# A change to a kernel

A Trainium2 kernel in raw Bass. Each change is traced through the code before it is run; then its result is given, and at the end why.

## The inputs

From the reference program:

~~~python
D_MODEL = 1024
BATCH = 1
SEQ = 256
DEPTH = 2
CHUNK = 64
Q_BLOCK = 128
EPS = 1e-6
N_MOD = 6
MLA_HEADS = 8
MLA_NOPE = 64
MLA_ROPE = 32
MLA_V = 64
Q_LORA = 256
KV_LORA = 128
ROPE_BASE = 10000.0
SB_HEADS = 8
SB_HEAD_DIM = 64
MLA_WIDTH = MLA_HEADS * MLA_V
SB_WIDTH = SB_HEADS * SB_HEAD_DIM
MIX_WIDTH = MLA_WIDTH + SB_WIDTH
IN_COLS = Q_LORA + KV_LORA + MLA_ROPE + 3 * SB_WIDTH
SPLIT_POINTS = (Q_LORA, Q_LORA + KV_LORA, Q_LORA + KV_LORA + MLA_ROPE,
                Q_LORA + KV_LORA + MLA_ROPE + SB_WIDTH,
                Q_LORA + KV_LORA + MLA_ROPE + 2 * SB_WIDTH)
D_FF = 2560
N_EXPERTS = 8
TOP_K = 2
D_FF_EXPERT = 3584
N_DENSE = (DEPTH + 1) // 2
N_MOE = DEPTH // 2
kernel_name = 'hymba_mla_stickbreaking_moe_adaln_chunk_causal'
_drawn_inputs = setup_inputs
def setup_inputs(seed: int = 0) -> dict:
    key = jax.random.key(seed)
    ks = jax.random.split(key, 24)
    f32 = jnp.float32
    def nrm(k, shape, scale):
        return jax.random.normal(k, shape, f32) * scale
    def gain(k, shape):
        return 1.0 + 0.1 * jax.random.normal(k, shape, f32)
    offset = jax.random.randint(ks[2], (BATCH, 1), 0, 64) * CHUNK
    positions = (offset + jnp.arange(SEQ, dtype=jnp.int32)[None, :]).astype(jnp.int32)
    return {
        'x': nrm(ks[0], (BATCH, SEQ, D_MODEL), 1.0),
        'c': nrm(ks[1], (BATCH, D_MODEL), 1.0),
        'positions': positions,
        'w_ada': nrm(ks[3], (DEPTH, D_MODEL, N_MOD * D_MODEL), 0.5 * D_MODEL ** -0.5),
        'b_ada': nrm(ks[4], (DEPTH, N_MOD * D_MODEL), 0.02),
        'g_mix': gain(ks[5], (DEPTH, D_MODEL)),
        'g_ffn': gain(ks[6], (DEPTH, D_MODEL)),
        'w_in': nrm(ks[7], (DEPTH, D_MODEL, IN_COLS), D_MODEL ** -0.5),
        'g_q_lat': gain(ks[8], (DEPTH, Q_LORA)),
        'w_uq': nrm(ks[9], (DEPTH, Q_LORA, MLA_HEADS * (MLA_NOPE + MLA_ROPE)), Q_LORA ** -0.5),
        'g_kv_lat': gain(ks[10], (DEPTH, KV_LORA)),
        'w_ukv': nrm(ks[11], (DEPTH, KV_LORA, MLA_HEADS * (MLA_NOPE + MLA_V)), KV_LORA ** -0.5),
        'g_grp_mla': gain(ks[12], (DEPTH, MLA_WIDTH)),
        'g_grp_sb': gain(ks[13], (DEPTH, SB_WIDTH)),
        'w_out': nrm(ks[14], (DEPTH, MIX_WIDTH, D_MODEL), MIX_WIDTH ** -0.5),
        'w_ff_gate': nrm(ks[15], (N_DENSE, D_MODEL, D_FF), D_MODEL ** -0.5),
        'w_ff_up': nrm(ks[16], (N_DENSE, D_MODEL, D_FF), D_MODEL ** -0.5),
        'w_ff_down': nrm(ks[17], (N_DENSE, D_FF, D_MODEL), D_FF ** -0.5),
        'w_router': nrm(ks[18], (N_MOE, D_MODEL, N_EXPERTS), D_MODEL ** -0.5),
        'b_router': nrm(ks[19], (N_MOE, N_EXPERTS), 0.01),
        'w_ex_gate': nrm(ks[20], (N_MOE, N_EXPERTS, D_MODEL, D_FF_EXPERT), D_MODEL ** -0.5),
        'w_ex_up': nrm(ks[21], (N_MOE, N_EXPERTS, D_MODEL, D_FF_EXPERT), D_MODEL ** -0.5),
        'w_ex_down': nrm(ks[22], (N_MOE, N_EXPERTS, D_FF_EXPERT, D_MODEL), D_FF_EXPERT ** -0.5),
        'g_final': gain(ks[23], (D_MODEL,)),
    }
def setup_inputs(seed=0):
    import zlib
    import numpy as np
    out = dict(_drawn_inputs(seed))
    spreads = {}
    factors = {'g_q_lat': 3.918, 'b_router': 7.861}
    for name, (base, spread) in spreads.items():
        noise = np.random.default_rng([zlib.crc32(name.encode()), seed]).standard_normal(out[name].shape)
        drawn = base * np.exp(spread * noise) if base else spread * noise
        out[name] = __import__('jax').numpy.asarray(drawn.astype(out[name].dtype))
    for name, factor in factors.items():
        out[name] = (out[name] * factor).astype(out[name].dtype)
    return out
~~~

## The kernel

This version passes the check below. Parts that the changes do not touch are left out, as marked.

~~~python
import math
from contextlib import ExitStack
from itertools import islice
import numpy as np
import concourse.bass as bass
from concourse import mybir
ALU = mybir.AluOpType
ACT = mybir.ActivationFunctionType
AX = mybir.AxisListType
F32 = mybir.dt.float32
F32R = mybir.dt.float32r
I32 = mybir.dt.int32
U32 = mybir.dt.uint32
P = 128
# ... lines 15 to 21 left out
HALF = 64
# ... lines 23 to 29 left out
def trunk_kernel(nc, x_in, c_in, positions, w_ada, b_ada, g_mix, g_ffn, w_in, g_q_lat, w_uq, g_kv_lat,
                 w_ukv, g_grp_mla, g_grp_sb, w_out, w_ff_gate, w_ff_up, w_ff_down, w_router, b_router,
                 w_ex_gate, w_ex_up, w_ex_down, g_final, out):
    L, D, _ = w_ada.shape
    T = x_in.shape[1]
    G = T // P
    KD = D // P
# ... lines 37 to 46 left out
    FC, EC = FF // 512, FE // 512
# ... lines 48 to 56 left out
        use = "pool" if (l, c) in POOL_SUMS else "dve"
# ... lines 58 to 171 left out
    TOGETHER = [tuple(range(c, min(c + 2, EC))) for c in range(0, EC, 2)]
# ... lines 173 to 176 left out
        for s, cs in enumerate(TOGETHER):
# ... lines 178 to 201 left out
    def by_row_pairs(v):
        return v.rearrange("p (a q k) -> p a k q", a=2, k=2)
    def in_blocks(v):
        return v.rearrange("p (a k q) -> p a k q", a=2, k=2)
    with ExitStack() as ctx:
        def sb(name, shape, dt=F32, where=None):
            return (where or ctx).enter_context(nc.sbuf_tensor(name, shape, dt))
        def sem(name):
            return ctx.enter_context(nc.semaphore(name))
        bank = [ctx.enter_context(nc.psum_tensor(f"bank{i}", [P, 512], F32)) for i in range(8)]
        lows = ExitStack()
        raw_low = sb("raw_low", [P, RAW, UNIT], F32R, where=lows)
        lows.close()
        raw = sb("raw", [P, RAW, UNIT])
        w_hi = sb("w_hi", [P, SPLIT, UNIT], F32R)
        landing = ExitStack()
        w_raw = sb("w_raw", [P, SPLIT, UNIT], where=landing)
        landing.close()
        w_lo = sb("w_lo", [P, SPLIT, UNIT], F32R)
        unused = ExitStack()
        pool_sum = sb("pool_sum", [P, 8, 512], where=unused)
        unused.close()
        fifth_hi = sb("fifth_hi", [P, UNIT], F32R)
        fifth_in = ExitStack()
        fifth_raw = sb("fifth_raw", [P, UNIT], where=fifth_in)
        fifth_in.close()
        fifth_lo = sb("fifth_lo", [P, UNIT], F32R)
        x = sb("x", [P, G, D])
        y = sb("y", [P, G, D])
# ... lines 231 to 236 stand in the diff
        early = ExitStack()
        q_t = sb("q_t", [QW, H, T], where=early)
        k_t = sb("k_t", [QW, H, T], where=early)
        early.close()
        late = ExitStack()
        more_hi = sb("more_hi", [P, UNIT], F32R, where=late)
        more_in = ExitStack()
        more_raw = sb("more_raw", [P, UNIT], where=more_in)
        more_in.close()
        more_lo = sb("more_lo", [P, UNIT], F32R, where=late)
        late.close()
        h_hi = sb("h_hi", [P, KD, T], F32R)
# ... lines 249 to 254 stand in the diff
        chunked = sb("chunked", [P, T])
        shift = sb("shift", [P, P], F32R)
        slot_no = sb("slot_no", [P, P])
        cols1 = sb("cols1", [P, P])
        cols2 = sb("cols2", [P, 32])
        mod = sb("mod", [P, L, 2, 2, KD])
        modt = sb("modt", [P, 2, KD])
# ... lines 262 to 265 left out
        summed = ExitStack()
        g_low = sb("g_low", [P, 2, 512], F32R, where=summed)
        u_low = sb("u_low", [P, 2, 512], F32R, where=summed)
        summed.close()
        ring_sum = sb("ring_sum", [P, 2, 512])
        final_gain = sb("final_gain", [P, D])
        wr = sb("wr", [P, KD, E])
# ... lines 273 to 304 left out
        hfn = sb("hfn", [P, KD, T], where=norm_only)
        norm_only.close()
        ff_sum = sb("ff_sum", [P, 6, 512], where=ffn)
        ffn.close()
        moe = ExitStack()
        general = ExitStack()
        acc = sb("acc", [P, G, D], where=general)
        general.close()
        second = ExitStack()
        second_ahead = sb("second_ahead", [P, UNIT], where=second)
        second.close()
        second_below = ExitStack()
        second_low = sb("second_low", [P, UNIT], F32R, where=second_below)
        second_below.close()
        routed = ExitStack()
        ys_hi = sb("ys_hi", [P, D], F32R, where=routed)
        ys_lo = sb("ys_lo", [P, D], F32R, where=routed)
        routed.close()
        hfm = sb("hfm", [P, KD, T], where=moe)
        e_act = sb("e_act", [P, 2, 512], where=moe)
# ... lines 325 to 331 stand in the diff
        first_ahead = sb("first_ahead", [P, UNIT], where=first)
        first.close()
        first_below = ExitStack()
        first_low = sb("first_low", [P, UNIT], F32R, where=first_below)
        first_below.close()
        scattered = ExitStack()
        gated_row = sb("gated_row", [P, 4, 512], where=scattered)
# ... lines 339 to 346 stand in the diff
        topf = sb("topf", [P, G, 8], where=moe)
        hot = sb("hot", [P, G, 2, E], where=moe)
        tw = sb("tw", [P, G, 4], where=moe)
        chosen = sb("chosen", [P, G, E], where=moe)
        comb = sb("comb", [P, G, E], where=moe)
        place = sb("place", [P, 2 * E + 1, COLS], where=moe)
        order_i = sb("order_i", [P, E], I32, where=moe)
        now = sb("now", [P, 4], where=moe)
        now_s = sb("now_s", [P, 4], where=moe)
        w_slot = sb("w_slot", [P, 2], where=moe)
        w_before = sb("w_before", [P, G], where=moe)
        full = sb("full", [P, 1], where=moe)
        full_i = sb("full_i", [P, 1], I32, where=moe)
        moe.close()
        pre = ExitStack()
# ... lines 362 to 387 left out
        cs_ready = sem("cs_ready"); w_done = sem("w_done"); stick_done = sem("stick_done"); pv_done = sem("pv_done")
# ... lines 389 to 399 left out
        place_done = sem("place_done"); order_ready = sem("order_ready"); shift_ready = sem("shift_ready")
        gate_kept = sem("gate_kept"); up_kept = sem("up_kept"); gate_added = sem("gate_added"); up_added = sem("up_added"); fsilu = sem("fsilu")
        fact_done = sem("fact_done"); f_tp = sem("f_tp"); fhi_done = sem("fhi_done"); flo_done = sem("flo_done")
# ... lines 403 to 405 left out
        hgs_ready = sem("hgs_ready"); hgs_high = sem("hgs_high"); hgs_done = sem("hgs_done")
# ... lines 407 to 437 left out
        def pair_in(n):
            if n in ahead_no:
                return ahead_in[ahead_no.index(n)], 16
            i, turn = place_of(n) % PAIR_RING, place_of(n) // PAIR_RING
# ... lines 442 to 447 stand in the diff
                return ff_sum[:, i, :]
            return pool_sum[:, i, :] if i < 8 else final_gain[:, (i - 8) * 512:(i - 7) * 512]
# ... lines 450 to 560 left out
        def _(pool):
# ... lines 562 to 604 left out
            for i in range(2):
                half = slice(i * RH, (i + 1) * RH)
# ... lines 607 to 609 left out
            pool.tensor_copy(shift[:, 0:HALF], ident[:, HALF:P]).then_inc(shift_ready, 1)
            pool.tensor_scalar(shift[:, HALF:P], ident[:, HALF:P], 0.0, None, ALU.mult).then_inc(shift_ready, 1)
            pool.wait_ge(cols_done, 1)
            for j, n in enumerate(units_of["pool"]):
# ... lines 614 to 616 left out
                for k in range(4):
# ... lines 618 to 620 left out
                    else:
                        done = 8 * i + 4 * half + k
                        pool.wait_ge(pool_sums, done)
                        pool.tensor_scalar(pool_sum[:, 5, :], w[:, k, :], ck, None, ALU.mult).then_inc(pool_terms, 1)
# ... lines 625 to 630 stand in the diff
            def link(ins):
                ins.then_inc(act_own, 1)
                own[0] += 1
                act_e.wait_ge(act_own, own[0])
            def hi(s):
# ... lines 636 to 640 left out
                act_e.activation(w_hi[:, s % SPLIT, 0:words], raw[:, n % RAW, 0:words], ACT.Copy).then_inc(hi_done, 1)
# ... lines 642 to 663 left out
            def evacuate(m, dst, gain, shift, ks=KD):
                for k in range(ks):
# ... lines 666 to 668 left out
                    if shift is None:
                        act_e.activation(dst[:, k, :], src, ACT.Copy, scale=gain(k)).then_inc(hf_done, 1)
                    else:
                        act_e.activation(dst[:, k, :], src, ACT.Identity, bias=shift(k), scale=gain(k)).then_inc(hf_done, 1)
            def hi_of(src, dst, landed, raw_at, used_at):
                act_e.wait_ge(landed, raw_at)
                act_e.wait_ge(split_used, used_at)
                act_e.activation(dst, src, ACT.Copy).then_inc(hi_done, 1)
# ... lines 677 to 682 left out
            act_e.activation(rows2[0:8, :], rows2[0:8, :], ACT.Silu).then_inc(c_silu, 1)
# ... lines 684 to 692 left out
            for l in range(L):
# ... lines 694 to 697 left out
                if l == 0:
# ... lines 699 to 704 left out
                    for j in range(2, 4):
                        act_e.activation(hf[:, 2 * j:2 * j + 2, :], bank[j][:, :].rearrange("p (k t) -> p k t", t=T),
                                         ACT.Copy).then_inc(late_rows, 1)
# ... lines 708 to 739 left out
                for g in range(G):
                    act_e.activation(lat[:, g, :], bank[g][:, 0:LAT], ACT.Copy).then_inc(lat_done, 1)
# ... lines 742 to 751 left out
                for g in range(G):
                    act_e.activation(v_sb[:, g, :], bank[2 + g][:, :], ACT.Copy).then_inc(vsb_done, 1)
# ... lines 754 to 756 left out
                for b in range(3):
                    col = 8 + 2 * l + b if b < 2 else 12 + l
                    src = bank[0][:, b * T:(b + 1) * T] if b < 2 else bank[1][:, 0:T]
                    act_e.activation(lat_t[:, b, :], src, ACT.Copy, scale=cols2[:, col:col + 1]).then_inc(latt_done, 1)
# ... lines 761 to 763 left out
                for g in range(G):
                    bq = 2 if g == 0 else 0
                    act_e.activation(q_tok[:, g, 0:5, :], bank[bq][:, 0:5 * QW].rearrange("p (h c) -> p h c", c=QW),
                                     ACT.Copy, scale=float(QW) ** -0.5).then_inc(qtok_done, 1)
                    act_e.activation(q_tok[:, g, 5:8, :], bank[bq + 1][:, 0:3 * QW].rearrange("p (h c) -> p h c", c=QW),
                                     ACT.Copy, scale=float(QW) ** -0.5).then_inc(qtok_done, 1)
# ... lines 770 to 774 left out
                for i in range(2):
                    kv = bank[2 + i][:, :].rearrange("p (h c) -> p h c", c=P)
                    act_e.activation(k_tok[:, 0, 4 * i:4 * i + 4, 0:HD], kv[:, :, 0:HD], ACT.Copy).then_inc(kv_act, 1)
                    act_e.activation(v_mla[:, 0, i * 256:(i + 1) * 256].rearrange("p (h c) -> p h c", c=HD),
                                     kv[:, :, HD:P], ACT.Copy).then_inc(kv_act, 1)
# ... lines 780 to 783 left out
                for i in range(0, 8, 2):
                    act_e.wait_ge(qk_tp, 8 * l + i + 1)
                    dst = (q_t if i < 4 else k_t)[:, 2 * (i % 4):2 * (i % 4) + 2, :]
                    act_e.activation(dst, bank[(4 + i) % 8][0:QW, :].rearrange("p (h t) -> p h t", t=T),
                                     ACT.Copy).then_inc(qt_act, 1)
                hi(s); s += 1
                for i in range(6 + 2):
                    if i < 6:
# ... lines 792 to 794 left out
                        if i >= 4:
                            act_e.wait_ge(cs_ready, t - 1)
# ... lines 797 to 849 left out
                if l == 0:
                    for j, (kind, c, half) in enumerate(ff_order):
                        if j >= FF_FIRST:
                            hi(s); s += 1
                        if (kind, half) == ("up", 1):
# ... lines 855 to 857 left out
                            for i in range(2):
                                act_e.activation(act[:, 2 * i:2 * i + 2, :], bank[i][:, :].rearrange("p (k t) -> p k t", t=T),
                                                 ACT.Silu).then_inc(silu_done, 1)
            def modulated_rows(of):
                for j in of:
# ... lines 863 to 865 left out
                    act_e.activation(y[:, g, half * 512:(half + 1) * 512], bank[i][:, :], ACT.Copy).then_inc(ym_done, 1)
# ... lines 867 to 874 left out
            def wide_rows(n):
                used((n, "L", "down", FINAL, 1))
                for i in range(2):
                    act_e.activation(ye_hi[:, i * 512:(i + 1) * 512], bank[4 + i][:, :], ACT.Copy,
                                     scale=w_slot[:, 0:1]).then_inc(yel_done, 1)
            def narrow_rows(n):
                used((n, "S", "down", FINAL, 1))
                for i in range(2):
                    act_e.activation(ys_hi[:, i * 512:(i + 1) * 512], bank[6 + i][:, :], ACT.Copy,
                                     scale=w_slot[:, 1:2]).then_inc(yes_done, 1)
            def evacuate_l(n, half):
                act_e.wait_ge(hgl_ready, n * 2 + (half + 1))
                act_e.activation(hg_hi[:, 4 * half:4 * half + 4, :],
                                 bank[1 if n > 0 else 6 + half][:, :].rearrange("p (k t) -> p k t", t=P),
# ... lines 889 to 896 stand in the diff
                act_e.activation(w_slot[:, i:i + 1], bank[6 + i][:, T:T + 1], ACT.Copy).then_inc(done, 1)
# ... lines 898 to 905 stand in the diff
                    act_e.wait_ge(f_tp, p * len(TOGETHER) + s)
                    act_e.activation(in_blocks(e_act[:, a, :]), by_row_pairs(bank[a][:, :]), ACT.Silu).then_inc(esilu, 1)
                def high_l(s, a):
                    act_e.wait_ge(e_tp, p * EC + (TOGETHER[s][a] + 1))
                    act_e.activation(e_hi[:, 4 * a:4 * a + 4, :],
                                     bank[turned_l(p, s, a)][:, :].rearrange("p (k t) -> p k t", t=P),
                                     ACT.Copy).then_inc(ehi_done, 1)
                def keep_gate(s, a):
                    used((p, "S", "gate", s, 2 * len(TOGETHER[s]) - 1))
                    act_e.activation(g_low[:, a, :], bank[a][:, :], ACT.Copy).then_inc(gate_kept, 1)
                def keep_up(q, s, a):
                    used((q, "S", "up", s, 2 * len(TOGETHER[s]) - 1))
# ... lines 918 to 924 stand in the diff
                        pair_hi_of(number[u])
                    mine, m = q == p, len(TOGETHER[s])
# ... lines 927 to 985 left out
            for i in range(2):
                act_e.wait_ge(row_gated, i + 1)
                act_e.activation(ye_hi[:, i * 512:(i + 1) * 512], e_act[:, i, :], ACT.Copy).then_inc(yel_done, 1)
            act_e.wait_ge(place_done, 1)
            more = act_e.value_load(full_i[0:1, 0:1])
            for i in range(2):
                act_e.wait_ge(row_gated, 2 + i + 1)
                act_e.activation(ys_hi[:, i * 512:(i + 1) * 512], e_act[:, i, :], ACT.Copy).then_inc(yes_done, 1)
            def rest_rows():
                for i in range(2):
                    act_e.activation(ye_hi[:, i * 512:(i + 1) * 512], bank[4 + i][:, :], ACT.Copy).then_inc(x_ye, 1)
            def rest_of_expert(q):
                def used(u):
                    act_e.wait_ge(split_used, q * NU + (S0 + E * NU + at[u] + 1))
                def high_t(c):
                    act_e.wait_ge(x_tp, q * EC + (c + 1))
                    act_e.activation(e_hi[:, 0:4, :], bank[2][:, :].rearrange("p (k t) -> p k t", t=P),
                                     ACT.Copy).then_inc(x_ehi, 1)
                for j, u in enumerate(order):
# ... lines 1005 to 1008 left out
                    if u == ("gate", 0, 0):
                        for i in range(2):
                            act_e.wait_ge(x_hg_ready, q * 2 + (i + 1))
                            act_e.activation(hg_hi[:, 4 * i:4 * i + 4, :],
                                             bank[6 + i][:, :].rearrange("p (k t) -> p k t", t=P), ACT.Copy).then_inc(x_high, 1)
# ... lines 1014 to 1016 left out
                    if u == ("gate", 1, 0):
                        act_e.wait_ge(x_sw_tp, q + 1)
                        act_e.activation(sel_t[:, :], bank[3][:, 0:T], ACT.Copy).then_inc(x_sw, 1)
                    if (kind, half) == ("up", 1):
# ... lines 1021 to 1023 left out
                        act_e.activation(in_blocks(e_act[:, 0, :]), by_row_pairs(bank[0][:, :]), ACT.Silu).then_inc(x_silu, 1)
# ... lines 1025 to 1048 left out
        def _(dve):
# ... lines 1050 to 1054 left out
            def lo(s):
# ... lines 1056 to 1058 left out
                dve.tensor_tensor(w_lo[:, s % SPLIT, 0:words], raw[:, n % RAW, 0:words],
                                  w_hi[:, s % SPLIT, 0:words].bitcast(F32), ALU.subtract).then_inc(lo_done, 1)
# ... lines 1061 to 1069 left out
            def split_operand(m, src, parts=range(4)):
                for j in parts:
                    if j == 0:
                        for k in range(2):
# ... lines 1074 to 1076 left out
                            dve.tensor_tensor(h_lo[:, k, :], src[:, k, :], h_hi[:, k, :].bitcast(F32),
                                              ALU.subtract).then_inc(h_done, 1)
# ... lines 1079 to 1083 left out
                    dve.tensor_tensor(h_lo[:, part, :], src[:, part, :], h_hi[:, part, :].bitcast(F32),
                                      ALU.subtract).then_inc(h_done, 1)
# ... lines 1086 to 1110 left out
            def mod_shift(l, i, b, c0):
                p0 = l * 48 + 24 * i
                dve.tensor_tensor(mod[:, l, i, 0, :], bank[b][:, c0:c0 + KD], cols1[:, p0:p0 + KD], ALU.add).then_inc(mod_done, 1)
            def mod_gain(l, i, b, c0):
# ... lines 1115 to 1117 left out
                dve.scalar_tensor_tensor(out=mod[:, l, i, 1, :], in0=modt[:, i, :], scalar=1.0,
                                         in1=cols1[:, gcol:gcol + KD], op0=ALU.add, op1=ALU.mult).then_inc(mod_done, 1)
# ... lines 1120 to 1175 left out
            for l in range(L):
# ... lines 1177 to 1266 left out
                for i in range(6 + 2):
# ... lines 1268 to 1274 left out
                    if i >= 2:
                        j = i - 2
                        t = 6 * l + j
                        dve.wait_ge(cs_ready, t + 1)
                        dve.tensor_tensor(zm[:, j % 3, :], zm[:, j % 3, :], bank[1][:, :],
                                          ALU.subtract).then_inc(w_done, 1)
# ... lines 1281 to 1370 left out
                if l == 0:
# ... lines 1372 to 1376 left out
                    def gated_ff(c):
# ... lines 1378 to 1386 left out
                        dve.tensor_tensor(a_lo[:, c % 2, :, :], act[:, :, :], a_hi[:, c % 2, :, :].bitcast(F32),
                                          ALU.subtract).then_inc(a_done, 1)
# ... lines 1389 to 1403 left out
            def lo_of(src, hi, lo, hi_at):
                dve.wait_ge(hi_done, hi_at)
                dve.tensor_tensor(lo, src, hi.bitcast(F32), ALU.subtract).then_inc(lo_done, 1)
# ... lines 1407 to 1427 left out
            dve.tensor_tensor(tw[:, :, 0], top[:, :, 1], top[:, :, 0], ALU.subtract).then_inc(rd_done, 1)
# ... lines 1429 to 1460 left out
            def split_l(n, half):
                dve.wait_ge(hgl_high, n * 2 + (half + 1))
                part = slice(4 * half, 4 * half + 4)
                dve.tensor_tensor(hg_lo[:, part, :], bank[1 if n > 0 else 6 + half][:, :].rearrange("p (k t) -> p k t", t=P),
                                  hg_hi[:, part, :].bitcast(F32), ALU.subtract).then_inc(hgl_done, 1)
            def select(slot, done):
                for g in range(G):
                    dve.tensor_scalar(sel[:, g, :], slot_no[:, :], slot[:, g:g + 1], None, ALU.is_equal).then_inc(done, 1)
# ... lines 1469 to 1512 left out
            for i, cap in enumerate((P, HALF)):
# ... lines 1514 to 1518 left out
            link(dve.scalar_tensor_tensor(out=full[:, :], in0=place[:, E - 1, 5:6], scalar=float(P // HALF), in1=full[:, :],
                                          op0=ALU.mult, op1=ALU.max))
            dve.tensor_copy(full_i[:, :], full[:, :]).then_inc(place_done, 1)
            def wide_low_rows(n):
                for i in range(2):
                    c = slice(i * 512, (i + 1) * 512)
                    dve.wait_ge(yel_done, n * 2 + (i + 1))
                    dve.scalar_tensor_tensor(out=ye_lo[:, c], in0=bank[4 + i][:, :], scalar=w_slot[:, 0:1],
                                             in1=ye_hi[:, c].bitcast(F32), op0=ALU.mult, op1=ALU.subtract).then_inc(yll_done, 1)
            def narrow_low_rows(n):
                for i in range(2):
                    c = slice(i * 512, (i + 1) * 512)
                    dve.wait_ge(yes_done, n * 2 + (i + 1))
# ... lines 1532 to 1538 stand in the diff
                g, half = i // 2, i % 2
                cs = slice(half * 512, (half + 1) * 512)
                dve.wait_ge(sc_ready, n * 4 + 4)
                dve.tensor_tensor(gated_row[:, i, :], bank[4 + i][:, :], gate_f[:, cs], ALU.mult).then_inc(acc_done, 1)
            def sum_row(n, i):
                g, half = i // 2, i % 2
                cs = slice(half * 512, (half + 1) * 512)
                dve.wait_ge(acc_done, n * 4 + i + 1)
                dve.tensor_tensor(x[:, g, cs], x[:, g, cs], gated_row[:, i, :], ALU.add).then_inc(row_added, 1)
# ... lines 1548 to 1561 stand in the diff
                    dve.wait_ge(esilu, p * EC + (TOGETHER[s][a] + 1))
                    dve.wait_ge(split_used, S0 + number[p, "L", "up", s, 2 * m - 1] + 1)
                    dve.tensor_tensor(in_blocks(e_act[:, a, :]), in_blocks(e_act[:, a, :]),
                                      by_row_pairs(bank[2 + a if s < FINAL else 3][:, :]), ALU.mult).then_inc(ea_done, 1)
                def low_l(s, a):
                    dve.wait_ge(ehi_done, p * EC + (TOGETHER[s][a] + 1))
                    dve.tensor_tensor(e_lo[:, 4 * a:4 * a + 4, :],
                                      bank[turned_l(p, s, a)][:, :].rearrange("p (k t) -> p k t", t=P),
                                      e_hi[:, 4 * a:4 * a + 4, :].bitcast(F32), ALU.subtract).then_inc(elo_done, 1)
                for u in body[p]:
# ... lines 1572 to 1574 left out
                    mine, m = q == p, len(TOGETHER[s])
# ... lines 1576 to 1649 left out
            def low_of_gated(dst, hi, copied, done, halves=range(2)):
                for i in halves:
                    c = slice(i * 512, (i + 1) * 512)
                    dve.wait_ge(copied, 2 * (PAIRS - 1) + i + 1)
                    dve.tensor_tensor(dst[:, c], e_act[:, i, :], hi[:, c].bitcast(F32), ALU.subtract).then_inc(done, 1)
            dve.wait_ge(f_tp, PAIRS * len(TOGETHER))
# ... lines 1656 to 1673 left out
            def rest_low_rows(n):
                for i in range(2):
                    c = slice(i * 512, (i + 1) * 512)
                    dve.wait_ge(x_ye, n * 2 + (i + 1))
                    dve.tensor_tensor(ye_lo[:, c], bank[4 + i][:, :], ye_hi[:, c].bitcast(F32),
                                      ALU.subtract).then_inc(x_yl, 1)
# ... lines 1680 to 1686 left out
            def rest_of_expert(q):
                def used(u):
                    dve.wait_ge(split_used, q * NU + (S0 + E * NU + at[u] + 1))
                def gated(c):
                    dve.wait_ge(x_silu, q * EC + (c + 1))
                    used(("up", c, 1))
                    dve.tensor_tensor(in_blocks(e_act[:, 0, :]), in_blocks(e_act[:, 0, :]), by_row_pairs(bank[1][:, :]), ALU.mult).then_inc(x_ea, 1)
                def low_t(c):
                    dve.wait_ge(x_ehi, q * EC + (c + 1))
                    dve.tensor_tensor(e_lo[:, 0:4, :], bank[2][:, :].rearrange("p (k t) -> p k t", t=P),
                                      e_hi[:, 0:4, :].bitcast(F32), ALU.subtract).then_inc(x_elo, 1)
                for j, u in enumerate(order):
                    kind, c, half = u
                    lo_of(raw[:, (N0 + j) % RAW, :], w_hi[:, j % SPLIT, :], w_lo[:, j % SPLIT, :], q * NU + (S0 + E * NU + j + 1))
                    if u == ("gate", 0, 0):
                        for i in range(2):
                            dve.wait_ge(x_high, q * 2 + (i + 1))
                            part = slice(4 * i, 4 * i + 4)
                            dve.tensor_tensor(hg_lo[:, part, :], bank[6 + i][:, :].rearrange("p (k t) -> p k t", t=P),
                                              hg_hi[:, part, :].bitcast(F32), ALU.subtract).then_inc(x_hg, 1)
# ... lines 1707 to 1735 left out
            with dve.Else():
                dve.wait_ge(fin_x, 4)
                dve.tensor_scalar(acc[:, :, :], x[:, :, :], 0.0, None, ALU.mult).then_inc(x_zero, 1)
                dve.tensor_scalar(sel_t[:, :], strict[:, :], 0.0, None, ALU.mult).then_inc(x_sw, 1)
# ... lines 1740 to 1752 left out
        def _(pe):
# ... lines 1754 to 1824 left out
            def rows_product(banks, cols, m=None, by_group=False):
                for half in range(2):
                    wh, wl = split_unit()
# ... lines 1828 to 1837 left out
            def rows_half(banks, cols, half, m=None):
                wh, wl = split_unit()
# ... lines 1840 to 1847 left out
            def columns_half(b0, half, m=None, between=None):
                wh, wl = split_unit()
# ... lines 1850 to 1861 left out
            def columns_by_parts(b0, half, m):
                wh, wl = split_unit_high()
# ... lines 1864 to 1887 left out
            pe.transpose(bank[0][:, 0:8], rows2[0:8, :], ident[0:8, 0:8]).then_inc(cols_tp, 1)
            pe.wait_ge(small_in, 16 * 7)
            pe.transpose(bank[1][:, 0:P], rows1[:, :], ident[:, :])
            pe.transpose(bank[1][:, P:P + 30], rows2[0:30, :], ident[0:30, 0:30]).then_inc(cols_tp, 1)
# ... lines 1892 to 1895 left out
            for l in range(L):
# ... lines 1897 to 1979 left out
                for i in range(6 + 3):
# ... lines 1981 to 1998 left out
                    if 1 <= i <= 6:
# ... lines 2000 to 2011 left out
                        last.then_inc(cs_ready, 1)
# ... lines 2013 to 2065 left out
                def group_product(b, half, operand=None, by_group=False):
                    wh, wl = split_unit()
# ... lines 2068 to 2092 left out
                if l == 0:
                    for c in range(FC + 1):
# ... lines 2095 to 2101 left out
                        if c > 0:
# ... lines 2103 to 2108 left out
                            for pair in range(2):
                                wh, wl = split_unit()
# ... lines 2111 to 2123 left out
            for k in range(KD):
                if k < KD - 2:
                    pe.wait_ge(hf_done, KD * (L * ONE_LAYER - 1) + k + 1)
                else:
                    pe.wait_ge(hfm_last, k - (KD - 2) + 1)
# ... lines 2129 to 2184 left out
            def pair(p):
# ... lines 2186 to 2193 left out
                def tiles(s, i):
                    m = len(TOGETHER[s])
                    per = 4 // m
                    return [(k, i * per + k, a) for k in range(per) for a in range(m)]
                def into_l(kind, s, i, banks):
                    wh, wl = unit((p, "L", kind, s, i))
                    for k, kk, a in tiles(s, i):
                        cs = slice(a * 512, (a + 1) * 512)
                        mm(bank[banks[a]][:, :], hg_hi[:, kk, :], wh[:, k, cs], start=kk == 0, stop=False, skip_group_check=True)
                        mm(bank[banks[a]][:, :], hg_lo[:, kk, :], wh[:, k, cs], start=False, stop=False, skip_group_check=True)
                    low_parts((p, "L", kind, s, i))
                    for k, kk, a in tiles(s, i):
                        cs = slice(a * 512, (a + 1) * 512)
                        last = mm(bank[banks[a]][:, :], hg_hi[:, kk, :], wl[:, k, cs], start=False, stop=kk == 7,
                                  skip_group_check=True)
                    last.then_inc(split_used, 1)
                def into_s(kind, s, i, banks):
# ... lines 2211 to 2222 stand in the diff
                        b = turned_l(p, s, a)
                        pe.wait_ge(ea_done, p * EC + (c + 1))
                        for t in range(4):
                            last = pe.transpose(bank[b][:, t * P:(t + 1) * P], e_act[:, a, t * P:(t + 1) * P], ident[:, :])
                        last.then_inc(e_tp, 1)
# ... lines 2228 to 2248 stand in the diff
                    c, pair_of = TOGETHER[s][i // 2], i % 2
                    tiles_of = [(half, k, 2 * pair_of + k) for half in range(2) for k in range(2)]
                    for half, k, kk in tiles_of:
                        cs = slice(half * 512, (half + 1) * 512)
                        mm(bank[4 + half][:, :], e_hi[:, 4 * (i // 2) + kk, :], wh[:, k, cs], start=c == 0 and kk == 0,
                           stop=False, skip_group_check=True)
                        mm(bank[4 + half][:, :], e_lo[:, 4 * (i // 2) + kk, :], wh[:, k, cs], start=False, stop=False,
                           skip_group_check=True)
                    low_parts((p, "L", "down", s, i))
                    for half, k, kk in tiles_of:
                        cs = slice(half * 512, (half + 1) * 512)
                        last = mm(bank[4 + half][:, :], e_hi[:, 4 * (i // 2) + kk, :], wl[:, k, cs], start=False,
                                  stop=c == LAST and kk == 3, skip_group_check=True)
                    last.then_inc(split_used, 1)
                def down_s(q, s, i):
                    wh, wl = unit((q, "S", "down", s, i))
                    c, pair_of = TOGETHER[s][i // 2], i % 2
# ... lines 2266 to 2288 left out
                S4 = len(TOGETHER)
                for s, chunks_of in enumerate(TOGETHER):
# ... lines 2291 to 2294 left out
                    if before_s > 0:
                        pe.wait_ge(fsilu, before_s)
# ... lines 2297 to 2304 left out
                        if i == (0 if s > 0 else 1) and before_s > 0:
                            turn_s(*old)
                    if s < FINAL and before_s > 0:
# ... lines 2308 to 2313 stand in the diff
                        pe.wait_ge(flo_done, p * S4 + s)
                        if s == 1:
                            pe.wait_ge(tl_done, p * 2 + 2)
                            pe.wait_ge(ts_done, p * 2 + 2)
                        for i in range(2 * len(TOGETHER[old[1]])):
                            down_s(*old, i)
                            if (s, i) == (FINAL, 1) and p + 1 < PAIRS:
                                gather_l(p + 1, 0)
                    pe.wait_ge(esilu, p * EC + (chunks_of[-1] + 1))
                    if s > 0:
# ... lines 2324 to 2329 stand in the diff
                            turn_l(0)
                        if (s, i) == (FINAL, 1) and p + 1 < PAIRS:
                            pe.wait_ge(hgl_done, p * 2 + 3)
# ... lines 2333 to 2350 left out
                    for i in range(n):
# ... lines 2352 to 2358 left out
                        if (s, i) == (0, 2):
                            if p > 0:
                                pe.wait_ge(acc_done, p * 4)
                            selection(6, sel, now, tl_ready)
                            selection(7, sel_s, now_s, ts_ready)
                if p == PAIRS - 1:
                    turn_s(p, FINAL)
                    pe.wait_ge(flo_done, PAIRS * S4)
                    for i in range(2):
                        down_s(p, FINAL, i)
            pe.wait_ge(ym_done, 2)
# ... lines 2370 to 2376 stand in the diff
            for i in range(4):
                ts, cs = slice(i // 2 * P, (i // 2 + 1) * P), slice(i % 2 * 512, (i % 2 + 1) * 512)
                mm(bank[i][:, :], sel_t[:, ts], ye_hi[:, cs], start=True, stop=False, skip_group_check=True)
                mm(bank[i][:, :], sel_t[:, ts], ye_lo[:, cs], start=False, stop=False, skip_group_check=True)
            for half in range(2):
                cs = slice(half * 512, (half + 1) * 512)
                pe.wait_ge(yls_done, 2 * (PAIRS - 1) + half + 1)
                for g in range(G):
                    ts = slice(g * P, (g + 1) * P)
# ... lines 2386 to 2388 left out
            def rest_gather(n):
                pe.wait_ge(x_sel, n * 2 + 2)
                for k in range(KD):
                    for g in range(G):
                        last = mm(bank[6 + k // 4][:, (k % 4) * P:(k % 4 + 1) * P], y[:, g, k * P:(k + 1) * P], sel[:, g, :],
# ... lines 2394 to 2407 left out
            def rest_of_expert(q):
# ... lines 2409 to 2415 left out
                def into(kind, c, b):
                    for half in range(2):
                        wh, wl = unit((kind, c, half))
# ... lines 2419 to 2432 left out
                def down(c, pair_of):
                    pe.wait_ge(x_elo, q * EC + (c + 1))
                    wh, wl = unit(("down", c, pair_of))
# ... lines 2436 to 2488 left out
~~~

## The check

Each version is built for the chip and then run in the instruction-level simulator with its race detector on. The run must end, and the outputs must be finite and agree with the reference within bounds. A version can fail by a data race, a semaphore race, a deadlock, NaN or inf, wrong values, a read of memory that it has not written, or a refusal by the build. The simulator fills memory that was never written with NaN and refuses most reads of bytes that still belong to an earlier tile.

## Change 1, to the kernel above

~~~diff
--- before.py
+++ after.py
@@ -231,6 +231,8 @@
         mixed = ExitStack()
         sel_s = sb("sel_s", [P, G, P], where=mixed)
         sel_ts = sb("sel_ts", [P, T], F32R, where=mixed)
+        sel = sb("sel", [P, G, P], where=mixed)
+        sel_t = sb("sel_t", [P, T], F32R, where=mixed)
         mixed.close()
         gate_m = sb("gate_m", [P, D])
         gate_f = sb("gate_f", [P, D])
@@ -249,6 +251,9 @@
         h_lo = sb("h_lo", [P, KD, T], F32R)
         ident = sb("ident", [P, P])
         ones = sb("ones", [P, P])
+        later = ExitStack()
+        shift_up = sb("shift_up", [P, P], F32R, where=later)
+        later.close()
         from_here = sb("from_here", [P, P])
         before = sb("before", [P, P])
         strict = sb("strict", [P, T])
@@ -325,7 +330,7 @@
         e_hi = sb("e_hi", [P, 8, P], F32R, where=moe)
         e_lo = sb("e_lo", [P, 8, P], F32R, where=moe)
         f_pack = sb("f_pack", [P, 8, P], F32R, where=moe)
-        gs_pack = sb("gs_pack", [P, KD, P], F32R, where=moe)
+        gs_pack = sb("gs_pack", [P, KD, 3 * HALF], F32R, where=moe)
         hg_hi = sb("hg_hi", [P, KD, P], F32R, where=moe)
         hg_lo = sb("hg_lo", [P, KD, P], F32R, where=moe)
         first = ExitStack()
@@ -339,8 +344,6 @@
         scattered.close()
         ye_hi = sb("ye_hi", [P, D], F32R, where=moe)
         ye_lo = sb("ye_lo", [P, D], F32R, where=moe)
-        sel = sb("sel", [P, G, P], where=moe)
-        sel_t = sb("sel_t", [P, T], F32R, where=moe)
         logits = sb("logits", [P, G, E], where=moe)
         top = sb("top", [P, G, 8], where=moe)
         topi = sb("topi", [P, G, 8], U32, where=moe)
@@ -442,6 +445,12 @@
             return ring_in[i], 16 * (turn + 1 + ((N0 + i) // RAW if i < RAW else 0))
         RAW_TURNS = sum(place_of(n) % PAIR_RING == 0 for n in unit_at.values())
         assert all(sum(r % PAIR_RING == i for r in unit_at) == RAW_TURNS for i in range(RAW))
+        def half_of(a):
+            return slice(a * HALF, (a + 1) * HALF)
+        def by_chunk(v, m):
+            return v.rearrange("p (a k) t -> p a k t", a=m)
+        def turned_s(m):
+            return bank[2][:, 0:4 * m * HALF].rearrange("p (k a t) -> p a k t", a=m, t=HALF)
         def sum_in_ff(r):
             i = r - IN_FF.start
             if i < 6:
@@ -625,6 +634,9 @@
                         pool.wait_ge(pool_terms, done - i)
                         ins = pool.tensor_tensor(pool_sum[:, i, :], pool_sum[:, i, :], pool_sum[:, 5, :], ALU.add)
                     ins.then_inc(pool_sums, 1)
+            pool.wait_ge(cs_ready, 6 * L)
+            pool.tensor_copy(shift_up[:, HALF:P], ident[:, 0:HALF]).then_inc(shift_ready, 1)
+            pool.tensor_scalar(shift_up[:, 0:HALF], ident[:, 0:HALF], 0.0, None, ALU.mult).then_inc(shift_ready, 1)
         @block.scalar
         def _(act_e):
             own = [0]
@@ -889,8 +901,10 @@
                                  ACT.Copy).then_inc(hgl_high, 1)
             def evacuate_s(n):
                 act_e.wait_ge(hgs_ready, n + 1)
-                act_e.activation(gs_pack[:, :, 0:HALF], bank[3 if n > 0 else 5][:, :].rearrange("p (k t) -> p k t", t=HALF),
-                                 ACT.Copy).then_inc(hgs_high, 1)
+                for c in (0, 2 * HALF):
+                    act_e.activation(gs_pack[:, :, c:c + HALF],
+                                     bank[3 if n > 0 else 5][:, :].rearrange("p (k t) -> p k t", t=HALF),
+                                     ACT.Copy).then_inc(hgs_high, 1)
             def keep_selection(i, n, ready, dst, done):
                 act_e.wait_ge(ready, n + 1)
                 act_e.activation(dst[:, :], bank[6 + i][:, 0:T], ACT.Copy).then_inc(done, 1)
@@ -898,8 +912,7 @@
             def high_s(p, s):
                 m = len(TOGETHER[s])
                 act_e.wait_ge(f_tp, p * len(TOGETHER) + s + 1)
-                act_e.activation(f_pack[:, 0:4 * m, 0:HALF], bank[2][:, 0:4 * m * HALF].rearrange("p (k t) -> p k t", t=HALF),
-                                 ACT.Copy).then_inc(fhi_done, 1)
+                act_e.activation(by_chunk(f_pack[:, 0:4 * m, 0:HALF], m), turned_s(m), ACT.Copy).then_inc(fhi_done, 1)
             def pair(p):
                 def silu_l(s, a):
                     used((p, "L", "gate", s, 2 * len(TOGETHER[s]) - 1))
@@ -918,7 +931,8 @@
                     act_e.activation(u_low[:, a, :], bank[2 + a][:, :], ACT.Copy).then_inc(up_kept, 1)
                 def silu_s(q, s, a):
                     act_e.wait_ge(gate_added, q * EC + (TOGETHER[s][a] + 1))
-                    act_e.activation(in_blocks(e_act[:, a, :]), by_row_pairs(bank[a][:, :]), ACT.Silu).then_inc(fsilu, 1)
+                    act_e.activation(in_blocks(e_act[half_of(a), 0, :]), by_row_pairs(bank[a][half_of(a), :]),
+                                     ACT.Silu).then_inc(fsilu, 1)
                 for u in body[p]:
                     q, who, kind, s, i = u
                     if number[u] >= 4:
@@ -1532,7 +1546,7 @@
                     dve.scalar_tensor_tensor(out=ys_lo[:, c], in0=bank[6 + i][:, :], scalar=w_slot[:, 1:2],
                                              in1=ys_hi[:, c].bitcast(F32), op0=ALU.mult, op1=ALU.subtract).then_inc(yls_done, 1)
             def split_s(n):
-                dve.wait_ge(hgs_high, n + 1)
+                dve.wait_ge(hgs_high, 2 * n + 1)
                 dve.tensor_tensor(gs_pack[:, :, HALF:P], bank[3 if n > 0 else 5][:, :].rearrange("p (k t) -> p k t", t=HALF),
                                   gs_pack[:, :, 0:HALF].bitcast(F32), ALU.subtract).then_inc(hgs_done, 1)
             def gate_row(n, i):
@@ -1548,14 +1562,14 @@
             def low_s(p, s):
                 m = len(TOGETHER[s])
                 dve.wait_ge(fhi_done, p * len(TOGETHER) + s + 1)
-                dve.tensor_tensor(f_pack[:, 0:4 * m, HALF:P], bank[2][:, 0:4 * m * HALF].rearrange("p (k t) -> p k t", t=HALF),
-                                  f_pack[:, 0:4 * m, 0:HALF].bitcast(F32), ALU.subtract).then_inc(flo_done, 1)
+                dve.tensor_tensor(by_chunk(f_pack[:, 0:4 * m, HALF:P], m), turned_s(m),
+                                  by_chunk(f_pack[:, 0:4 * m, 0:HALF], m).bitcast(F32), ALU.subtract).then_inc(flo_done, 1)
             def gated_s(p, s):
                 for a, c in enumerate(TOGETHER[s]):
                     dve.wait_ge(fsilu, p * EC + (c + 1))
                     dve.wait_ge(up_added, p * EC + (c + 1))
-                    dve.tensor_tensor(in_blocks(e_act[:, a, :]), in_blocks(e_act[:, a, :]), by_row_pairs(bank[2 + a][:, :]),
-                                      ALU.mult).then_inc(fact_done, 1)
+                    rows = in_blocks(e_act[half_of(a), 0, :])
+                    dve.tensor_tensor(rows, rows, by_row_pairs(bank[2 + a][half_of(a), :]), ALU.mult).then_inc(fact_done, 1)
             def pair(p):
                 def gated_l(s, a):
                     m = len(TOGETHER[s])
@@ -2211,12 +2225,13 @@
                     wh, wl = unit((p, "S", kind, s, i))
                     for k, kk, a in tiles(s, i):
                         cs = slice(a * 512, (a + 1) * 512)
-                        mm(bank[banks[a]][:, :], gs_pack[:, kk, :], wh[:, k, cs], start=kk == 0, stop=False, skip_group_check=True)
+                        mm(bank[banks[a]][:, :], gs_pack[:, kk, a * HALF:a * HALF + P], wh[:, k, cs], start=kk == 0, stop=False,
+                           skip_group_check=True)
                     low_parts((p, "S", kind, s, i))
                     for k, kk, a in tiles(s, i):
                         cs = slice(a * 512, (a + 1) * 512)
-                        last = mm(bank[banks[a]][:, :], gs_pack[:, kk, :], wl[:, k, cs], start=False, stop=kk == 7,
-                                  skip_group_check=True)
+                        last = mm(bank[banks[a]][:, :], gs_pack[:, kk, a * HALF:a * HALF + P], wl[:, k, cs], start=False,
+                                  stop=kk == 7, skip_group_check=True)
                     last.then_inc(split_used, 1)
                 def turn_l(s):
                     for a, c in enumerate(TOGETHER[s]):
@@ -2228,21 +2243,19 @@
                 def add_gate(s):
                     for a, c in enumerate(TOGETHER[s]):
                         pe.wait_ge(gate_kept, p * EC + (c + 1))
-                        mm(bank[a][:, :], shift[:, :], g_low[:, a, :], start=False, stop=True,
+                        mm(bank[a][:, :], (shift, shift_up)[a][:, :], g_low[:, a, :], start=False, stop=True,
                            skip_group_check=True).then_inc(gate_added, 1)
                 def add_up(s):
                     for a, c in enumerate(TOGETHER[s]):
                         pe.wait_ge(up_kept, p * EC + (c + 1))
-                        mm(bank[2 + a][:, :], shift[:, :], u_low[:, a, :], start=False, stop=True,
+                        mm(bank[2 + a][:, :], (shift, shift_up)[a][:, :], u_low[:, a, :], start=False, stop=True,
                            skip_group_check=True).then_inc(up_added, 1)
                 def turn_s(q, s):
                     for a, c in enumerate(TOGETHER[s]):
                         pe.wait_ge(fact_done, q * EC + (c + 1))
-                    for a, c in enumerate(TOGETHER[s]):
-                        for t in range(4):
-                            o = (4 * a + t) * HALF
-                            last = pe.transpose(bank[2][:, o:o + HALF], e_act[0:HALF, a, t * P:(t + 1) * P],
-                                                ident[0:HALF, 0:HALF])
+                    n = HALF * len(TOGETHER[s])
+                    for t in range(4):
+                        last = pe.transpose(bank[2][:, t * n:(t + 1) * n], e_act[0:n, 0, t * P:(t + 1) * P], ident[0:n, 0:n])
                     last.then_inc(f_tp, 1)
                 def down_l(s, i):
                     wh, wl = unit((p, "L", "down", s, i))
@@ -2308,6 +2321,7 @@
                         pe.wait_ge(flo_done, p * S4 + s)
                     if s == 0 and p > 0:
                         pe.wait_ge(hgs_done, p + 1)
+                        pe.wait_ge(hgs_high, 2 * (p + 1))
                     for i in range(n):
                         into_l("up", s, i, (2, 3) if s < FINAL else (3,))
                     if before_s > 0:
@@ -2324,6 +2338,7 @@
                         turn_l(s)
                     if (p, s) == (0, 0):
                         pe.wait_ge(hgs_done, 1)
+                        pe.wait_ge(hgs_high, 2)
                     for i in range(n):
                         into_s("gate", s, i, (0, 1))
                         if s == 0 and p > 0 and i == 1:
@@ -2370,7 +2385,7 @@
             gather_l(0, 0)
             pe.wait_ge(ym_done, 4)
             gather_l(0, 1)
-            pe.wait_ge(shift_ready, 2)
+            pe.wait_ge(shift_ready, 4)
             for p in range(PAIRS):
                 pair(p)
             pe.wait_ge(yll_done, 2 * PAIRS)
~~~

### Trace

1. The diff, in order:
 - `sel`, `sel_t` move into `mixed`, under `gate_m`.
 - `shift_up` [P, P] is laid under `from_here`.
 - `gs_pack` grows from 128 to 192 columns.
 - Helpers `half_of`, `by_chunk`, `turned_s` (bank 2) appear.
 - Pool fills `shift_up` after `cs_ready` 12 and raises `shift_ready`.
 - `evacuate_s` copies twice, and `hgs_high` counts 2 per gather.
 - `high_s`/`low_s` use the new views of `f_pack` and bank 2.
 - `silu_s`/`gated_s` use partitions `half_of(a)` of `e_act[:, 0, :]`.
 - `split_s` waits for `2 * n + 1`.
 - `into_s` takes columns `a * HALF:a * HALF + P`.
 - `add_gate`/`add_up` choose `shift` or `shift_up`.
 - `turn_s` transposes both chunks in one go.
 - PE gains `hgs_high` waits and `shift_ready` 4.

2. `mixed`: `sel_s` takes 2*128*4 = 1024 bytes, `sel_ts` 256*4 = 1024, `sel` 1024 and `sel_t` 1024, so 4096 in all. `gate_m` is 1024*4 = 4096 bytes, so nothing spills into `gate_f`. Could `gate_m` still be live when `sel` is written? It is the mixer gate, and `sel_s` already took its bytes after routing in the MoE. `select` writes through DVE, and `sel_t` is copied by `keep_selection` only after a selection product. The last read of `gate_m` is in omitted lines. The printed lines show no new early writer.

3. `shift_up` covers 512 bytes, exactly `from_here`. Pool waits `cs_ready` 6 * L = 12. The PE raises it once per head step, six a layer on `last`, so 12 is the last product of layer 1. The Trainium skill's TensorE page says matmuls complete in program order, so earlier cumulative products have finished too. A further reader of `from_here` is not printed.

4. Contents of the shifts. `shift[:, 0:HALF] = ident[:, HALF:P]` gives out[m] += low[64+m]. `shift_up[:, HALF:P] = ident[:, 0:HALF]` gives out[64+m] += low[m], and columns 0:64 are zero. All 128 columns are written before `shift_ready` reaches 4, and PE waits for 4 ahead of `pair(p)`. Both Pool writes are into disjoint columns. Pool's sums precede them and do not depend on a pair, so no cycle appears.

5. `gs_pack` layout: columns 0:64 high, 64:128 low, 128:192 high. For a=0 `into_s` takes 0:128 = [high|low]; for a=1 it takes 64:192 = [low|high]. Chunk 1 therefore has high rows on partitions 64:128 and low rows on 0:64, and `shift_up` adds 0:64 onto 64:128. That is the required sum. The operand ends at 64+128 = 192, inside the new width. The growth is 8*64*4 = 2048 bytes, while `sel`/`sel_t` leave `moe`, which gives back 2048.

6. `hgs_high`: gather n raises it to 2n+1 after columns 0:64 and to 2n+2 after columns 128:192. `split_s(0)` waits 1, `split_s(1)` waits 3; both cover the high part it reads. PE waits `hgs_high` 2 for pair 0 and 2(p+1) for later pairs, along with `hgs_done`. So both high copies and the low copy exist before use, and bank 3 or 5 is free afterwards. Is there an overlap? The second ScalarE copy may read bank 5 while DVE reads bank 5 in `split_s`. The Trainium skill's PSUM page says reads against reads on one bank and quadrant can collide on hardware. No bytes are written by either, so it is no ordinary data race, but it stays as a secondary risk for the detector.

7. `silu_s`: for a=0, `e_act[0:64, 0, :]` from `bank[0][0:64]`; for a=1, `e_act[64:128, 0, :]` from `bank[1][64:128]`. `gated_s` multiplies with `bank[2][0:64]` and `bank[3][64:128]`. One operand is PSUM, partition starts are 0 and 64, and shapes agree at (2, 2, 128). The single-chunk s=3 uses only partitions 0:64. `up_added` c+1 is waited for, so the sums are in place.

8. `turn_s` for m=2: n = 128; for t = 0..3, bank 2 columns t*128:(t+1)*128 receive block t. Within each block, columns 0:64 are chunk 0 and 64:128 are chunk 1. The bank order is therefore (t, a, token). The input is `e_act[0:128, 0, ...]` with `ident[0:128, 0:128]`, legal. For m=1: n = 64 and bank order is (t, token). Both chunks' `fact_done` waits precede the transposes, so bank 2 has been read by `gated_s` before being overwritten.

9. Does the evacuation put each block where `down_s` looks? Destination `by_chunk(f_pack[:, 0:8, 0:HALF], 2)` has "p (a k) t -> p a k t": shape (128, 2, 4, 64), slot 4a+k. Source `turned_s(2)` has "p (k a t) -> p k a t": shape (128, 4, 2, 64), bank order unchanged. The two views differ in the order of a and k. Walking both in sequence, 64 elements at a time:
 - source (k0,a0) to slot 0, correct;
 - source (k0,a1) to slot 1, where chunk 0 block 1 belongs;
 - source (k1,a0) to slot 2, where chunk 0 block 2 belongs;
 - source (k1,a1) to slot 3;
 - source (k2,a0) to slot 4, where chunk 1 block 0 belongs;
 - source (k3,a1) to slot 7, correct by chance.

10. Could a later reader undo it? `low_s` uses the same `turned_s(m)` with `by_chunk` destinations, so high and low agree with each other but both hold permuted blocks. `down_s` sets `c, pair_of = TOGETHER[s][i // 2], i % 2`; its product lines are omitted, but the printed `down_l` uses slot 4*(i//2)+kk, and the previous `turn_s` put chunk a, block t at (4a+t)*64, copied straight to slot 4a+t. No `down_s` hunk changes that convention. Slots 1..6 thus meet weight rows of other blocks for s = 0, 1, 2. With s = 3, m = 1, the order happens to be right in sequence (1,4,64 against 4,1,64).

11. Size of the error: six of eight 128-row blocks in three of four steps are multiplied by wrong rows of `w_ex_down`, for every narrow expert pass holding real rows. Those products are full-size contributions, finite since every f_pack byte is written. The unequal shapes might also be refused by a builder check; the per-partition element counts are equal (512), and the Trainium skill does not say that such views are refused.

12. Weighing: the misplaced f_pack blocks are met on every schedule and flow to the output. The two-reader overlap on bank 5 or 3 depends on timing and writes nothing. A shape refusal would come earlier, at build, but no printed line establishes one. The forecast is finite, wrong values from the narrow experts' down projection.

Verdict before the run: it gives wrong values (chance of passing: 4 in 100).

### Result

The version failed with a data race.

~~~text
PsumBankConflict: PSUM bank conflict (core 0): DVE READ(bank5) and the earlier Activation READ(bank5) both use PSUM bank 5, partitions 0-31, and nothing orders them: the earlier instruction is Activation instruction #327 and engine DVE is only synchronized with Activation instructions through #326.
Prior Instruction I-2374 : ACT Activation out=[dt.float32r@gs_pack_set+128:[[1536, 128], [192, 8], [1, 64]]] in=[dt.float32@bank5_set:[[512, 128], [1, 512]], 0, 1, 0] func=ActivationFunctionType.Copy  update:S[hgs_high]++1
Current Instruction I-5257 : DVE TensorTensor wait:S[hgs_high]>=1 out=[dt.float32r@gs_pack_set+64:[[1536, 128], [192, 8], [1, 64]]] in=[dt.float32@bank5_set:[[512, 128], [1, 512]], dt.float32@gs_pack_set:[[1536, 128], [192, 8], [1, 64]]] op=AluOpType.subtract  update:S[hgs_done]++1
~~~

## Trying a fix

Step 6 found it: `split_s(0)` waits for `hgs_high` 1, Activation #326; #327 still reads bank 5. DVE needs both copies: `2 * n + 2`. Step 9's block order in `by_chunk` is the same change's second, value fault, mended too by giving both views order (k, a).

~~~diff
--- before.py
+++ after.py
@@ -449,5 +449,5 @@
             return slice(a * HALF, (a + 1) * HALF)
         def by_chunk(v, m):
-            return v.rearrange("p (a k) t -> p a k t", a=m)
+            return v.rearrange("p (a k) t -> p k a t", a=m)
         def turned_s(m):
             return bank[2][:, 0:4 * m * HALF].rearrange("p (k a t) -> p a k t", a=m, t=HALF)
@@ -1547,5 +1547,5 @@
                                              in1=ys_hi[:, c].bitcast(F32), op0=ALU.mult, op1=ALU.subtract).then_inc(yls_done, 1)
             def split_s(n):
-                dve.wait_ge(hgs_high, 2 * n + 1)
+                dve.wait_ge(hgs_high, 2 * n + 2)
                 dve.tensor_tensor(gs_pack[:, :, HALF:P], bank[3 if n > 0 else 5][:, :].rearrange("p (k t) -> p k t", t=HALF),
                                   gs_pack[:, :, 0:HALF].bitcast(F32), ALU.subtract).then_inc(hgs_done, 1)
~~~

Count 2n+2 is reached only after both ScalarE copies, and the second waits for nothing from DVE that the first does not, so the bank reads are ordered without a cycle. With `by_chunk` in (k, a) order, block k of chunk a lands in slot 4a+k, as before the change. The four-dimensional views keep their size and no space changes. The remaining risk lies in unprinted readers of `from_here` or `gate_m`, or in the reuse of `e_act`; a pass is likely. Chance of passing: 77 in 100.

The patched version gave wrong values.

~~~text
output 0 (1, 256, 1024): relative error 8.427e-02 (under 2e-2 is asked for); farthest at (0, 169, 38): 1.0512467622756958 for 2.4816110134124756
~~~

### A second try, on top of the first

The run shows the race gone: with 2n+2 DVE is ordered behind both ScalarE reads of bank 5. Relative error 8.427e-02 comes from the first try's second edit, whose cause was wrong. `turn_s` leaves block t of chunk a at (t*m+a)*64 of bank 2. Step 9 and that edit took `turned_s` to end in k, a order; a search for that line finds it 0 times in the version, so its view is likely already a, k. Then the original `by_chunk`, also a, k, pairs bank (k*2+a)*64 with slot 4a+k, while the edited k, a view moves six of eight blocks: bank (k0,a1) takes slot 4a+k in the wrong turn, with `high_s` and `low_s` alike. The repair restores `by_chunk` as the change wrote it and keeps the wait.

~~~diff
--- before.py
+++ after.py
@@ -449,5 +449,5 @@
             return slice(a * HALF, (a + 1) * HALF)
         def by_chunk(v, m):
-            return v.rearrange("p (a k) t -> p k a t", a=m)
+            return v.rearrange("p (a k) t -> p a k t", a=m)
         def turned_s(m):
             return bank[2][:, 0:4 * m * HALF].rearrange("p (k a t) -> p a k t", a=m, t=HALF)
~~~

With `by_chunk` back in a, k order, both views walk chunk then block, so each slot 4a+k of `f_pack` gets its own block and meets its own weight rows. The wait for `2 * n + 2` stays, so the bank 5 conflict stays closed. No count or space changes. The remaining risk is an independent value fault or a later race in left-out lines; a pass is likely. Chance of passing: 88 in 100.

The patched version passed the check.

The run confirms that ordering DVE after both copies cures the conflict, though the patched version was not run on a chip. It gives up the overlap of `split_s` with the second ScalarE copy. "Step 9's block order in `by_chunk`" was no fault: that edit brought in the wrong values, and the last try undoes it. Under that edit bank block (k0, a1) did not take slot 4a+k, which is slot 4, but went to slot 2. "its view is likely already a, k" needs no guess: the printed `turned_s` ends in `-> p a k t`.

## Why change 1 failed

The rule that decides is on the Trainium skill's PSUM page: two engines may not use one bank and quadrant at once, even when both read. Before the change `evacuate_s` made one copy, and the wait for `n + 1` covered it. For n > 0 the same lines expose bank 3.

On a chip the overlap could return wrong data: the page measured a ScalarE read beside a VectorE read as an error, and says that colliding readers mostly get wrong data.

The wrong values of the first try have a rule of their own. A copy pairs the elements of its two views in order, so both must list the dimensions alike. `turned_s` lists a before k, and so does `by_chunk` as the change wrote it.

The trace in hindsight. Step 6 found the pair and kept it only as "a secondary risk": "No bytes are written by either, so it is no ordinary data race". It had already cited the rule against read-read pairs, and the result classes the conflict as a data race. Step 12 repeats the mistake when it sets the overlap aside because it "depends on timing and writes nothing": nothing orders the two reads.

Step 9 is false. It gave `turned_s(2)` the shape (128, 4, 2, 64), but the right-hand side `p a k t` yields (128, 2, 4, 64). Element (a, k) is bank block (k, a) and goes to slot 4a+k. The permuted blocks of steps 10 to 12, the "six of eight" of step 11 and the doubt about unequal shapes fall with it. The first try trusted step 9 and got wrong values; the patched version has `by_chunk` as the change wrote it and passed.

To carry over. When a PSUM evacuation is split into two copies and another engine waits only for the first, check that the second copy does not touch the bank and quadrant that the other engine uses, or that something orders the two; reads by two engines on one bank and quadrant count as a conflict where nothing orders them. Work out a rearranged view from its right-hand side before calling its order wrong.
